# A change to a kernel

A Trainium2 kernel in raw Bass. Each change is traced through the code before it is run; then its result is given, and at the end why.

## The inputs

From the reference program:

~~~python
D_MODEL = 1024
BATCH = 1
SEQ = 512
DEPTH = 2
GRID_W = 64
CTX_LEN = 256
N_MIXERS = 2
BLK = 128
WINDOW = 128
ROPE_BASE = 10000.0
EPS = 1e-6
NEG_INF = -1e30
A_HEADS = 16
A_KV_HEADS = 4
A_GROUP = A_HEADS // A_KV_HEADS
A_HEAD_DIM = 64
A_WIDTH = A_HEADS * A_HEAD_DIM
A_KV_WIDTH = A_KV_HEADS * A_HEAD_DIM
A_IN = A_WIDTH + 2 * A_KV_WIDTH + A_WIDTH
B_HEADS = 16
B_NOPE = 64
B_ROPE = 32
B_V = 64
B_Q_RANK = 256
B_KV_RANK = 128
B_WIDTH = B_HEADS * B_V
B_IN = B_Q_RANK + B_KV_RANK + B_ROPE + B_WIDTH
CHUNK = 64
HEAD_DIM = 64
ROPE_THETA = 10000.0
A_Q_HEADS = (D_MODEL // 2) // HEAD_DIM
A_KV_HEADS_2 = A_Q_HEADS // 4
A_WINDOW = 128
A_PREV_CHUNKS = A_WINDOW // CHUNK
B_KEY_DIM = 128
B_VAL_DIM = 128
B_HEADS_2 = (D_MODEL // 2) // B_VAL_DIM
B_BLOCK = 32
C_HEADS = D_MODEL // HEAD_DIM
C_PREV_CHUNKS = 8
REL_CLIP = 128
D_FF = 2816
CONV_WIDTH = 3
A_Q_DIM = A_Q_HEADS * HEAD_DIM
A_KV_DIM = A_KV_HEADS_2 * HEAD_DIM
B_QK_DIM = B_HEADS_2 * B_KEY_DIM
ODD_IN = 3 * C_DIM
def setup_inputs(seed=0):
    out = dict(first_inputs(seed))
    for name, value in second_inputs(seed + 1).items():
        if name != "x":
            out[name + "_2"] = value
    return out
def setup_inputs(seed=0):
    import zlib
    import numpy as np
    out = dict(_drawn_inputs(seed))
    spreads = {}
    factors = {'norm_g_0': 4.621,
     'a_sinks_0': 8.0,
     'norm_g_1': 7.003,
     'b_q_norm_1': 8.0,
     'b_kv_norm_1': 4.59,
     'even_sinks_2': 8.0,
     'hgrn_norm_w_2': 3.477,
     'ffn_conv_b_2': 3.54}
    for name, (base, spread) in spreads.items():
        noise = np.random.default_rng([zlib.crc32(name.encode()), seed]).standard_normal(out[name].shape)
        drawn = base * np.exp(spread * noise) if base else spread * noise
        out[name] = __import__('jax').numpy.asarray(drawn.astype(out[name].dtype))
    for name, factor in factors.items():
        out[name] = (out[name] * factor).astype(out[name].dtype)
    return out
~~~

## The kernel

This version passes the check below. Parts that the changes do not touch are left out, as marked.

~~~python
from contextlib import ExitStack
import numpy as np
import concourse.bass as bass
from concourse import mybir
F32 = mybir.dt.float32
BF16 = mybir.dt.bfloat16
F32R = mybir.dt.float32r
U8 = mybir.dt.uint8
U32 = mybir.dt.uint32
ALU = mybir.AluOpType
ACT = mybir.ActivationFunctionType
AX_X = mybir.AxisListType.X
P = 128
D = 1024
KC = D // P
S = 512
C = 256
R = S + C
# ... lines 19 to 24 left out
HD = 64
# ... lines 26 to 44 left out
    def mark(self, *key):
        self.n += 1
        self.values[(self.name, key)] = self.n
        return self.sem, 1
# ... lines 49 to 53 left out
def build(nc, d, out, band_dram, values, final):
    ctx = ExitStack()
    with ctx:
        def sb(name, shape, dt=F32):
            return ctx.enter_context(nc.sbuf_tensor(name, shape, dt))
        def signal(name):
            return Signal(ctx.enter_context(nc.semaphore(name)), name, values, final)
        ps = ctx.enter_context(nc.psum_tensor("ps", [P, 8, 512], F32))
        base = {"free": 0}
        overlays = []
        def over(name, offset, floats, dt=F32):
            with nc.sbuf_tensor("pad_" + name, [P, max(offset, 1)], F32) if offset else ExitStack():
                with nc.sbuf_tensor(name, [P, floats], dt) as t:
                    overlays.append(offset + floats)
                    return t
        AR = 12288
        SQR = AR + 18688
        HH = over("HH", 0, KC * R, F32R)[:, :].rearrange("p (k r) -> p k r", r=R)
# ... lines 72 to 78 stand in the diff
        YT = over("YT", NT * D, NT * D)[:, :].rearrange("p (t c) -> p t c", c=D)
        GROW = over("GROW", 2 * NT * D, D)
        ARENA = over("ARENA", AR, 18688)
        SQ0 = over("SQ0", AR, KC * R)[:, :].rearrange("p (k r) -> p k r", r=R)
        SQ = over("SQ", SQR, 2 * R)[:, :].rearrange("p (a b) -> p a b", b=R)
        ACC = over("ACC", SQR + 2 * R, R)[:, :]
# ... lines 85 to 87 left out
        TMP = over("TMP", SQR, 4 * 512)[:, :].rearrange("p (a b) -> p a b", b=512)
        VR = over("VR", SQR, 4 * P)[:, :].rearrange("p (t c) -> p t c", c=P)
        HM = over("HM", SQR + 512, P)
        MROW = over("MROW", SQR + 3 * 512, 256)
        maskf = over("maskf", SQR + 1024, 512)[:, :]
        def arena_r(name, offset, n, width=S):
            return over(name, AR + offset, n * width, F32R)[:, :].rearrange("p (k r) -> p k r", r=width)
        a_oh, a_ol = arena_r("a_oh", 0, 8, R), arena_r("a_ol", 10752, 8, R)
        e_oh = [arena_r("e_oh0", 0, 4), arena_r("e_oh1", 7680, 4)]
# ... lines 97 to 102 stand in the diff
                over("a_q2_1", SQR, 2 * R, F32R)[:, :].rearrange("p (h r) -> p h r", r=R)]
        e_kh = over("e_kh", PK, 2 * S, F32R)[:, :].rearrange("p (j r) -> p j r", r=S)
        e_kl = arena_r("e_kl", 2048, 2)
        e_q2 = [over(f"e_q2_{i}", PK + (2 + 2 * i) * S, 2 * S, F32R)[:, :].rearrange("p (h r) -> p h r", r=S)
                for i in range(2)]
        o_kh, o_kl, o_q2 = [over(f"o_{n}", PK + 2 * i * S, 2 * S, F32R)[:, :].rearrange("p (b r) -> p b r", r=S)
                            for i, n in enumerate(("kh", "kl", "q2"))]
        o_bh, o_bl = arena_r("o_bh", 13312, 2), arena_r("o_bl", 12288, 2)
        f_h, f_l = arena_r("f_h", 0, 10), arena_r("f_l", 5120, 10)
# ... lines 112 to 117 stand in the diff
        WL = sb("WL", [P, SPLIT, SLOT], F32R)
        COL = sb("COL", [P, 4 * P])
        ROPE = sb("ROPE", [P, 2, 512])
# ... lines 121 to 136 left out
        STAT = sb("STAT", [P, 4, 8])
# ... lines 138 to 144 left out
        def part(a, n):
            return ARENA[:, a:a + n]
# ... lines 147 to 159 left out
        landed = [ctx.enter_context(nc.semaphore(f"landed{i}")) for i in range(RAW)]
        vecs_in = ctx.enter_context(nc.semaphore("vecs_in"))
        consts_in = ctx.enter_context(nc.semaphore("consts_in"))
        ada_in = [ctx.enter_context(nc.semaphore(f"ada_in{i}")) for i in range(4)]
        rows_in = ctx.enter_context(nc.semaphore("rows_in"))
        ext_in = ctx.enter_context(nc.semaphore("ext_in"))
        rope_in = [ctx.enter_context(nc.semaphore(f"rope_in{i}")) for i in range(3)]
        band_in = [ctx.enter_context(nc.semaphore(f"band_in{i}")) for i in range(2)]
        grow_in = ctx.enter_context(nc.semaphore("grow_in"))
        heads_in = ctx.enter_context(nc.semaphore("heads_in"))
        stored = ctx.enter_context(nc.semaphore("stored"))
# ... lines 171 to 202 left out
        for hf in range(2):
# ... lines 204 to 248 left out
        def ahead(act, key, more):
            upto = min(split_at[key] + more, len(split_keys) - 1)
            while split_done[0] <= upto:
# ... lines 252 to 255 left out
                nc.scalar.activation(parts_of(k)[0], raw_slot(k), ACT.Copy).then_inc(*split_hi.mark(k))
# ... lines 257 to 261 left out
        def claim(pe, b, *next_readers):
            for sgn, key in readers[b]:
                pe.wait_ge(*sgn[key])
            readers[b] = list(next_readers)
            return ps[:, b, :]
# ... lines 267 to 271 left out
        def t_bank(key):
            b = TB[turn["t"] % len(TB)]
            turn["t"] += 1
            values[("bank", key)] = b
            return b
        def bank(key):
            return ps[:, values.get(("bank", key), 0), :]
# ... lines 279 to 290 left out
        def sum_squares(pool, st, k, rows):
# ... lines 292 to 296 left out
            nc.gpsimd.tensor_tensor(ACC[:, 0:rows], SQ[:, 0, 0:rows] if k == 1 else ACC[:, 0:rows],
                                    SQ[:, k % 2, 0:rows], ALU.add).then_inc(*summed.mark(st, k))
# ... lines 299 to 339 left out
                        ins = nc.tensor.matmul(ps[32 * j:32 * j + 32, values[("bank", ("ss", "n0", a))], 0:n],
                                               ones[:, 0:32], SQ0[:, 4 * g + j, a:a + n], start=(g == 0), stop=(g == 1))
# ... lines 342 to 354 left out
                ins = nc.tensor.matmul(ps[32 * j:32 * j + 32, values[("bank", ("ss", st))], :], ones[:, 0:32],
                                       TMP[:, j, :], start=(g == 0), stop=(g == 1))
# ... lines 357 to 366 left out
        def late_parts_act(act, st, ready, w):
            for k in range(8):
# ... lines 369 to 373 left out
                nc.scalar.activation(TMP[:, k % 4, :], XC[:, k, 0:S], ACT.Square).then_inc(*squared.mark(st, k))
            act.wait_ge(*statted[st, 7])
            nc.scalar.activation(TMP[:, 0, :], bank(("ss", st)), ACT.Copy).then_inc(*act_out.mark("ss", st))
        def late_root_act(act, st, first):
# ... lines 378 to 382 left out
            nc.scalar.activation(R2B, bank(("rinv", st, 0)), ACT.Copy).then_inc(*act_out.mark("r2", st))
# ... lines 384 to 417 left out
            tl = A["jobs"][r]["tiles"][i]
            n = 2 * (A["at"](r, i) % 2)
            return ps[:, n:n + 2, :].rearrange("p a b -> p (a b)")[:, tl["off"]:tl["off"] + tl["n"] * P]
        def att_scores(pe, A, r, i):
# ... lines 422 to 429 left out
            for c0, w, lhs, rhs in job["tiles"][i]["parts"]:
                c0 += job["tiles"][i]["off"]
# ... lines 432 to 436 left out
            ins.then_inc(*scores_made.mark(A["name"], r, i))
        def att_max(dve, A, r, i):
# ... lines 439 to 441 left out
            dve.wait_ge(*scores_made[A["name"], r, i])
# ... lines 443 to 447 left out
            nc.vector.tensor_scalar(nb, MX[:, t % 4:t % 4 + 1], -A["scale"],
                                    NSINK[:, job["sink"]:job["sink"] + 1], ALU.mult, ALU.min)\
                .then_inc(*max_made.mark(A["name"], r, i))
        def att_exp(act, A, r, i):
# ... lines 452 to 454 left out
            if t >= 4:
                q, j = A["seq"][t - 4]
                act.wait_ge(*turned[A["name"], q, j, len(A["jobs"][q]["tiles"][j]["lots"]) - 1])
            nc.scalar.activation(PB[:, t % 4, 0:job["tiles"][i]["n"] * P], score_span(A, r, i), ACT.Exp,
                                 bias=NB[:, r % 4, i:i + 1], scale=A["scale"], accum_out=SUM[:, r % 4, i:i + 1])\
# ... lines 460 to 473 left out
        def att_spread(pe, A, r):
# ... lines 475 to 478 left out
            for i in range(A["jobs"][r]["nq"]):
                for h in (r - 1, r):
                    p0 = HD * (h % 2)
# ... lines 482 to 495 left out
            for g, (first, blks, eng) in enumerate(A["jobs"][r]["tiles"][i]["lots"]):
# ... lines 497 to 503 left out
        def att_keep(eng_name, A, r, i):
            for g, (first, blks, eng) in enumerate(A["jobs"][r]["tiles"][i]["lots"]):
# ... lines 506 to 517 left out
                else:
                    nc.scalar.activation(dst, src, ACT.Copy).then_inc(*pt_act.mark(*key))
        def att_pv(pe, A, r, q0, q1):
# ... lines 521 to 525 left out
                        for g, (first, blks, eng) in enumerate(A["jobs"][h]["tiles"][i]["lots"]):
                            pe.wait_ge(*(pt_dve if eng == "dve" else pt_act)[A["name"], h, i, g])
            for q in range(q0, q1):
                for h in (r - 1, r):
                    blk, a, z, v = A["jobs"][h]["pv"][q]
                    p0 = HD * (h % 2)
# ... lines 532 to 570 left out
        def att_act(act, A):
            for t in range(A["steps"]):
                r, i = att_at(A, t)
                q, j = att_at(A, t - 2)
                if q is not None:
# ... lines 576 to 585 stand in the diff
                    q = A["spread_at"][t]
                    g = A["gate"](A["jobs"][q])
                    pool.wait_ge(*bc_made[A["name"], q])
# ... lines 589 to 593 left out
        def pair_q_high(act, A, m, hh):
            p0, q2 = HD * hh, A["q2"][m % 2]
            if m >= 2:
                n = A["per"] * (m - 1) - 1
                act.wait_ge(*scores_made[A["name"], n, A["jobs"][n]["nq"] - 1])
            nc.scalar.activation(q2[p0:p0 + HD, hh, :], A["q"][p0:p0 + HD, m, :], ACT.Copy)\
                .then_inc(*act_out.mark("q2", A["name"], m, hh))
        def pair_q_low(dve, A, m, hh):
            p0, q2 = HD * hh, A["q2"][m % 2]
# ... lines 603 to 606 left out
        def pair_k_high(act, A, j):
            nc.scalar.activation(A["kh"][:, j, :], A["k"][:, j, :], ACT.Copy).then_inc(*act_out.mark("kh", A["name"], j))
        def pair_k_low(dve, A, j):
            dve.wait_ge(*act_out["kh", A["name"], j])
            nc.vector.tensor_tensor(A["kl"][:, j, :], A["k"][:, j, :], A["kh"][:, j, :].bitcast(F32), ALU.subtract)\
                .then_inc(*dve_out.mark("kl", A["name"], j))
        def pair_prep(A):
# ... lines 614 to 628 left out
            def wait(pe, r, i):
                if i == 0:
                    m = r // A["per"]
                    pe.wait_ge(*dve_out["q2", A["name"], m, r % 2])
                    pe.wait_ge(*dve_out["kl", A["name"], m // 2])
            A.update({"prep_act": act_step_, "prep_dve": dve_step_, "score_wait": wait})
# ... lines 635 to 660 left out
        swap8 = [i ^ 8 for i in range(32)]
# ... lines 662 to 664 left out
        def rope_products(dve, key, src, cos, sin, n, swap, made=act_out):
            kp = src.shape[0]
            dve.wait_ge(*made[("raw",) + key])
            nc.vector.stream_shuffle(TMP[0:kp, 2, 0:n], src, swap).then_inc(*dve_out.mark("swapped", *key))
            nc.vector.tensor_tensor(TMP[0:kp, 3, 0:n], src, cos, ALU.mult).then_inc(*dve_out.mark("cosed", *key))
            dve.wait_ge(*dve_out[("swapped",) + key])
            nc.vector.tensor_tensor(TMP[0:kp, 2, 0:n], TMP[0:kp, 2, 0:n], sin, ALU.mult)\
                .then_inc(*dve_out.mark("sinned", *key))
        def rope_sum(dve, key, dsts, n):
            dve.wait_ge(*dve_out[("sinned",) + key])
            for dst, p0, p1 in dsts:
                ins = nc.vector.tensor_tensor(dst, TMP[p0:p1, 2, 0:n], TMP[p0:p1, 3, 0:n], ALU.add)
            ins.then_inc(*dve_out.mark("roped", *key))
            dve.wait_ge(*dve_out[("roped",) + key])
        raw = [TMP[:, 0, :], TMP[:, 1, :]]
        raw_user = {}
        a_q = part(0, 6144).rearrange("p (m r) -> p m r", r=R)
        a_k = part(6144, 3072).rearrange("p (j r) -> p j r", r=R)
        a_v = part(9216, 1536).rearrange("p (t n) -> p t n", n=256)
        a_g = part(10752, 6144).rearrange("p (m r) -> p m r", r=R)
        b_v = part(0, 6144).rearrange("p (t n) -> p t n", n=1024)
# ... lines 686 to 695 stand in the diff
        e_qb = part(3584, 2048).rearrange("p (m r) -> p m r", r=S)
        e_f = part(5632, 2048).rearrange("p (m r) -> p m r", r=S)
        e_kk = part(7680, 2048).rearrange("p (m r) -> p m r", r=S)
        e_cum = part(9728, 2048).rearrange("p (m r) -> p m r", r=S)
        e_kd = part(11776, 2048).rearrange("p (m r) -> p m r", r=S)
        e_gb = part(13824, 2048).rearrange("p (m r) -> p m r", r=S)
# ... lines 702 to 715 left out
        def tile(n, parts, lots, off=0):
            return {"n": n, "parts": parts, "lots": lots, "off": off}
        def a_jobs():
            jobs = []
            for m in range(8):
                for seg in ("lat", "ctx"):
                    for hh in range(2):
                        p0, kv = HD * hh, m // 2
                        kh, kl = a_kh[:, kv, :], a_kl[:, kv, :]
                        v = lambda blk: a_v[:, blk, kv * HD:(kv + 1) * HD]
                        tiles = []
# ... lines 727 to 749 left out
        def two_parts(dve, hi, lo, src, done):
            chain(dve, dve_step, nc.vector.tensor_copy(hi, src))
            nc.vector.tensor_tensor(lo, src, hi.bitcast(F32), ALU.subtract).then_inc(*o_made.mark(*done))
# ... lines 753 to 755 left out
        def a_keep(dve, job, r):
            m, seg = job["pair"]
            r0, nr = (0, S) if seg == "lat" else (S, C)
# ... lines 759 to 765 left out
        def a_parts_pool(pool, job):
# ... lines 767 to 769 left out
            r0, nr = (0, S) if seg == "lat" else (S, C)
            g = a_gate(job)
            pool.wait_ge(*dve_out["a scaled", m, seg])
            nc.gpsimd.tensor_copy(a_oh[:, m, r0:r0 + nr], g).then_inc(*pool_out.mark("a high", m, seg))
# ... lines 774 to 802 left out
        def a_fill_dve(dve, t):
# ... lines 804 to 816 left out
            if r < len(fillers):
                key = ("ada",) + fillers[r]
                dve.wait_ge(*grouped[key])
                if fillers[r][2] == 0:
                    if r:
                        dve.wait_ge(*grouped["mods", *fillers[r - KC][:2]])
# ... lines 823 to 827 left out
        ATT_A = pair_prep(finish_att({"name": "A", "jobs": a_jobs(), "scale": HD ** -0.5, "keep_o": a_keep, "parts_pool": a_parts_pool,
# ... lines 829 to 834 left out
                                      "q": a_q, "k": a_k, "q2": a_q2, "kh": a_kh, "kl": a_kl}))
        def b_jobs():
            jobs = []
            for m in range(16):
# ... lines 839 to 847 stand in the diff
            return jobs
        def b_gate(job):
            return b_g[:, job["pair"][0], :]
        def b_keep(dve, job, r):
# ... lines 852 to 896 stand in the diff
                            "score_wait": b_wait})
        def e_jobs():
            jobs = []
            for m in range(4):
                for hh in range(2):
                    p0, kv = HD * hh, m // 2
                    v = lambda blk: e_v[:, blk, kv * HD:(kv + 1) * HD]
                    tiles = []
# ... lines 905 to 928 left out
        def o_jobs():
            jobs = []
            for m in range(16):
                p0 = HD * (m % 2)
                tiles = []
# ... lines 934 to 944 left out
        def o_prep_act(act, m, i):
            p0 = HD * (m % 2)
            o0 = HD - p0
            if i == 0:
                if m >= 2:
                    act.wait_ge(*scores_made["O", m - 2, 3])
# ... lines 951 to 956 left out
        def o_prep_dve(dve, m, i):
            p0 = HD * (m % 2)
# ... lines 959 to 974 left out
        ATT_O = finish_att({"name": "O", "jobs": o_jobs(), "scale": 1.0, "keep_o": o_keep, "score_wait": o_wait,
# ... lines 976 to 1003 left out
        def gpsimd_program(pool):
            pool.dma_start(ROPE[:, :, :], d["k_rope_a"]).then_inc(rope_in[0], 16)
# ... lines 1006 to 1022 left out
            pool.wait_ge(*dve_out["roped", "aq", 7])
            pool.dma_start(ROPE[:, :, :], d["k_rope_b"]).then_inc(rope_in[1], 16)
            for m in range(8):
                split_low(pool, split_keys[split_at["a_o", m] + 2])
                sum_squares(pool, "n1", m, R)
            pool.wait_ge(*x_made["ao", 7, "ctx"])
            pool.dma_start(b_ukv, d["b_w_ukv_1"]).then_inc(heads_in, 16)
# ... lines 1030 to 1036 stand in the diff
            split_low(pool, ("e_gb", 3))
            pool.wait_ge(*o_made["E", (3, "lat")])
            for m in range(8):
                split_low(pool, split_keys[split_at["e_o", m] + 2])
# ... lines 1041 to 1048 left out
            for m in range(16):
                if m >= 2:
                    pool.wait_ge(*scores_made["O", m - 2, 3])
# ... lines 1052 to 1057 left out
                nc.gpsimd.tensor_tensor(o_bl[:, m % 2, :], o_band[:, m % 2, :], o_bh[:, m % 2, :].bitcast(F32),
                                        ALU.subtract).then_inc(*pool_out.mark("band low", m))
# ... lines 1060 to 1071 left out
        def split_low(pool, key):
            while low_done[0] <= split_at[key]:
# ... lines 1074 to 1077 left out
                nc.gpsimd.tensor_tensor(lo, raw_slot(k), hi.bitcast(F32), ALU.subtract).then_inc(*split_lo.mark(k))
# ... lines 1079 to 1081 left out
        def tensor_program(pe):
# ... lines 1083 to 1091 left out
            for t in range(6):
                for hf in range(2):
# ... lines 1094 to 1099 left out
                    ins.then_inc(*x_turned.mark(t, hf))
# ... lines 1101 to 1106 left out
                    ins = nc.tensor.matmul(ps[32 * g:32 * g + 32, values[("bank", "ada0")], :], SIL[:, k, :],
                                           ada0(k)[:, 512 * g:512 * (g + 1)], start=(k == 0), stop=(k == 7))
# ... lines 1109 to 1208 left out
        def mixer_a_pe(pe):
# ... lines 1210 to 1218 left out
            pe.wait_ge(*dve_out["roped", "aq", 7])
            pe.wait_ge(*act_out["ag", 7, "ctx"])
# ... lines 1221 to 1224 left out
        def mixer_b_pe(pe):
# ... lines 1226 to 1230 left out
            for m in range(8):
                lin(pe, "bg", ("b_g", m), m, h_at, LAT, lambda m, s: (act_out, ("bg", m)))
                if m == 1:
                    norm_stats(pe, "nkv", 1, 6, 2)
                    norm_stats(pe, "nq", 2, 4, 1)
                if m == 2:
# ... lines 1237 to 1256 stand in the diff
            for m in range(8):
                lin(pe, "bo", ("b_o", m), m, lambda r0, nr: lambda k: b_g[:, k, r0:r0 + nr], LAT,
                    lambda m, s: (x_made, ("bo", m)), split=False,
                    ready=(lambda k: o_made["B", (k, "lat")]) if m == 0 else None)
        def even_pe(pe):
# ... lines 1262 to 1278 left out
            pe.wait_ge(*dve_out["roped", "eq", 3])
# ... lines 1280 to 1321 left out
                        ins = nc.tensor.matmul(ps[:, values[("bank", ("gd", n, q))], t * P:(t + 1) * P], g_ke[rows, t, :],
                                               e_i[rows, t, n * P:(n + 1) * P], start=True, stop=True,
                                               tile_position=(32 * q, 0))
# ... lines 1325 to 1345 left out
        def turn_y(pe, m):
            b = lin_bank(("yt", m))
            claim(pe, b, (dve_out, ("yt", m)))
            pe.wait_ge(*dve_out["part", 1, 2, m])
# ... lines 1350 to 1352 left out
        def ffn_pe(pe, l):
            before, after = ("s02", "s03") if l == 0 else ("s12", "s13")
            for what, i in ffn_order():
# ... lines 1356 to 1369 left out
                if l == 1 and i == 2:
                    for t in range(NT):
                        for hf in range(2):
# ... lines 1373 to 1377 left out
                            ins.then_inc(*x_turned.mark("out", t, hf))
# ... lines 1379 to 1416 left out
        def scalar_program(act):
# ... lines 1418 to 1464 left out
            nc.scalar.activation(mrow0, bank("ada0"), ACT.Copy).then_inc(*act_out.mark("mrow0"))
# ... lines 1466 to 1468 left out
            for m in range(2):
                copy_out(act, raw[m % 2], ("ak", m, "lat"), ("raw", "ak", m))
                act.wait_ge(*grouped["ak", m, "ctx"])
# ... lines 1472 to 1481 left out
            for m in range(8):
                act.wait_ge(*dve_out["roped", "aq", m - 2] if m >= 2 else dve_out["roped", "ak", m])
# ... lines 1484 to 1491 left out
            act.wait_ge(*dve_out["roped", "aq", 7])
# ... lines 1493 to 1497 left out
            for m in range(8):
                act.wait_ge(*x_made["ao", m, "ctx"])
# ... lines 1500 to 1503 left out
            for s, r0, nr in BOTH:
                copy_out(act, b_ckv[:, r0:r0 + nr], ("ckv", 0, s), ("ckv", s))
            ahead(act, ("b_ckv", 0), 3)
            act.wait_ge(*grouped["kr", 0, "lat"])
# ... lines 1508 to 1516 stand in the diff
                ahead(act, ("b_cq", m), 3)
            act.wait_ge(*dve_out["krs"])
            norm_act(act, "nkv", 1, lambda k: b_ckv, lambda k: act_out["cq", 1], R)
            norm_sqrt(act, "nkv", 1, 6)
            norm_act(act, "nq", 2, lambda k: b_cq[:, k, :], lambda k: act_out["cq", k], S)
            act.wait_ge(*diag_made["nkv"])
            norm_sqrt(act, "nq", 2, 4)
            for m in range(8):
# ... lines 1525 to 1534 stand in the diff
            ahead(act, ("e_f", 0), 2)
            late_parts_act(act, "s00", lambda k: x_made["nf", k], 0)
            ahead(act, ("e_f", 0), 4)
# ... lines 1538 to 1554 left out
            for i in range(2):
                ahead(act, ("e_i", i, 0), 2)
                for t in range(4):
                    copy_out(act, e_i[:, t, i * 256:(i + 1) * 256], (f"ei{i}", t), (f"ei{i}", t),
                             scale=STAT[:, 1, t:t + 1])
# ... lines 1560 to 1608 left out
        def hgrn_act_gates(act):
# ... lines 1610 to 1612 left out
            for n in range(4):
                act.wait_ge(*dve_out["lc", n])
                nc.scalar.activation(e_qb[:, n, :], e_cum[:, n, :], ACT.Exp).then_inc(*act_out.mark("ec", n))
                nc.scalar.activation(e_kd[:, n, :], e_cum[:, n, :], ACT.Exp, scale=-1.0).then_inc(*act_out.mark("enc", n))
# ... lines 1617 to 1630 left out
        def ffn_act(act, l):
# ... lines 1632 to 1639 left out
            def high(m):
# ... lines 1641 to 1643 left out
                nc.scalar.activation(f_h[:, m % 10, :], f_e[:, m % 2, :], ACT.Copy).then_inc(*act_out.mark("fh", l, m))
            for what, i in ffn_order():
# ... lines 1646 to 1650 left out
                else:
# ... lines 1652 to 1656 left out
                    for m in range(8):
                        if i == 2:
                            act.wait_ge(*dve_out["part", l, 2, m])
                            norm_square(act, after, m, y_of[after][:, m, :], S)
                        ahead(act, ("down", l, i, m), 2)
        def vector_program(dve):
# ... lines 1663 to 1681 left out
            nc.vector.tensor_tensor(LB[:, 2, :], l1, LB[:, 0, :], ALU.subtract).then_inc(*dve_out.mark("lbd"))
# ... lines 1683 to 1715 left out
            normed_parts(dve, "n1", 1)
            dve.wait_ge(rope_in[1], 16)
            dve.wait_ge(*act_out["kr", "lat"])
# ... lines 1719 to 1727 stand in the diff
                ins = nc.vector.scalar_tensor_tensor(b_ckv[:, a:a + n], b_ckv[:, a:a + n], col("b_kv_norm_1", 0),
                                                     bank(("rinv", "nkv", a // P))[:, 0:n], ALU.mult, ALU.mult)
            ins.then_inc(*dve_out.mark("ckvn"))
            dve.wait_ge(*rinv_made["nkv", 4])
            norm_recip(dve, "nq", 4)
            dve.wait_ge(*rinv_made["nq", 0])
            for k in range(2):
# ... lines 1735 to 1745 stand in the diff
            dve.wait_ge(*rinv_made["nf", 0])
            for k in range(9):
                if k < 8:
# ... lines 1749 to 1799 left out
        def normed_parts(dve, st, l=None, w=None):
            dve.wait_ge(*rinv_made[st, 0 if l is None else 4])
# ... lines 1802 to 1849 left out
        def even_dve(dve):
# ... lines 1851 to 1866 left out
            for n in range(4):
                dve.wait_ge(*act_out["ef", n])
                nc.vector.tensor_scalar(e_f[:, n, :], e_f[:, n, :], LB[:, 5, n:n + 1], LB[:, 4, n:n + 1],
                                        ALU.mult, ALU.add).then_inc(*dve_out.mark("f0", n))
# ... lines 1871 to 1955 left out
        def ffn_dve(dve, l):
            cw, cb = f"conv_w{l}", "ffn_conv_b_2"
            y = y_of["s03" if l == 0 else "s13"]
            def conv(m):
# ... lines 1960 to 1968 left out
                nc.vector.scalar_tensor_tensor(c[:, 2:S], u[:, 0:S - 2], col(cw, m), c[:, 2:S],
                                               ALU.mult, ALU.add).then_inc(*dve_out.mark("conv", l, m))
# ... lines 1971 to 1975 left out
            def low(m):
                dve.wait_ge(*act_out["fh", l, m])
                nc.vector.tensor_tensor(f_l[:, m % 10, :], f_e[:, m % 2, :], f_h[:, m % 10, :].bitcast(F32),
                                        ALU.subtract).then_inc(*dve_out.mark("fa", l, m))
            for what, i in ffn_order():
# ... lines 1981 to 1991 left out
                for m in range(8):
# ... lines 1993 to 1998 left out
                    else:
                        dve.wait_ge(*dve_out["part", l, i - 1, m])
                        ins = nc.vector.tensor_tensor(y[:, m, :], src, y[:, m, :], ALU.add)
                    ins.then_inc(*dve_out.mark("part", l, i, m))
# ... lines 2003 to 2019 left out
def rope_tables():
    def axial(rot_dim):
# ... lines 2022 to 2027 left out
        return np.cos(ang).T, np.sin(ang).T
    ca, sa = axial(64)
    cb, sb_ = axial(32)
    p = np.arange(P)
    s16 = np.where(p % 32 < 16, -1.0, 1.0)[:, None].astype(np.float32)
    s8 = np.where(np.arange(32) % 16 < 8, -1.0, 1.0)[:, None].astype(np.float32)
# ... lines 2034 to 2042 stand in the diff
    e = np.stack([np.cos(ang)[at], np.sin(ang)[at] * s16], 1).astype(np.float32)
    return a.astype(np.float32), b, e.astype(np.float32)
def constants():
    a, b, e = rope_tables()
    rot = np.zeros((P, 2, P), np.float32)
    r = np.arange(P)
# ... lines 2049 to 2066 left out
def lay_out(inputs):
    a = {n: np.ascontiguousarray(v) for n, v in inputs.items()}
    for n in ("c", "c_ctx", "norm_g_0", "ada_b_0", "norm_g_1", "ada_b_1", "b_q_norm_1", "b_kv_norm_1",
              "final_g", "norm_w_2", "hgrn_lb_logits_2", "hgrn_norm_w_2", "ffn_conv_b_2"):
        a[n] = a[n].reshape(-1, P)
    cols = np.arange(a["even_w_in_2"].shape[2])
# ... lines 2073 to 2078 stand in the diff
    a.update(constants())
    return a
def program(nc, arrays, values, final):
# ... lines 2082 to 2095 left out
~~~

## The check

Each version is built for the chip and then run in the instruction-level simulator with its race detector on. The run must end, and the outputs must be finite and agree with the reference within bounds. A version can fail by a data race, a semaphore race, a deadlock, NaN or inf, wrong values, a read of memory that it has not written, or a refusal by the build. The simulator fills memory that was never written with NaN and refuses most reads of bytes that still belong to an earlier tile.

## Change 1, to the kernel above

~~~diff
--- before.py
+++ after.py
@@ -72,7 +72,6 @@
         HL = over("HL", KC * R, KC * R, F32R)[:, :].rearrange("p (k r) -> p k r", r=R)
         PB = over("PB", 0, 4 * R)[:, :].rearrange("p (t n) -> p t n", n=R)
         PT0, PT1 = [over(f"PT{i}", 4 * R + i * 6 * S, 6 * S)[:, :].rearrange("p (b q) -> p b q", q=S) for i in range(2)]
-        BQ = over("BQ", KC * R + 6 * S, 4 * S)[:, :].rearrange("p (b r) -> p b r", r=S)
         GB = over("GB", 0, 5120)
         ADA = over("ADA", 0, 6 * 2 * D)
         OUTB = over("OUTB", 0, NT * D)
@@ -97,6 +96,9 @@
         e_ol = [arena_r("e_ol0", 9728, 4), arena_r("e_ol1", 11776, 4)]
         o_oh, o_ol = arena_r("o_oh", 0, 8), arena_r("o_ol", 4096, 8)
         PK = KC * R + 6 * S
+        b_qh, b_ql = [over(n, PK + 2 * i * S, 2 * S, F32R)[:, :].rearrange("p (b r) -> p b r", r=S)
+                      for i, n in enumerate(("b_qh", "b_ql"))]
+        b_rh, b_rl = [over(n, PK + (4 + i) * S, S, F32R)[:, :] for i, n in enumerate(("b_rh", "b_rl"))]
         a_kh = over("a_kh", PK, 4 * R, F32R)[:, :].rearrange("p (j r) -> p j r", r=R)
         a_kl = arena_r("a_kl", 6144, 4, R)
         a_q2 = [arena_r("a_q2_0", 16896, 2, R),
@@ -112,6 +114,9 @@
         ctx.enter_context(nc.sbuf_tensor("regions", [P, max(overlays)], F32))
         XC = sb("XC", [P, KC, R])
         raww = sb("raww", [P, RAW, SLOT])
+        with nc.sbuf_tensor("b_kk", [P, 4 * R], F32R) as t:
+            b_kk = t[:, :].rearrange("p (b r) -> p b r", r=R)
+            b_kh, b_kl = b_kk[:, 0:2, :], b_kk[:, 2:4, :]
         WH = sb("WH", [P, SPLIT, SLOT], F32R)
         with nc.sbuf_tensor("PT2", [P, 6 * S], F32) as t:
             PT = [PT0, PT1, t[:, :].rearrange("p (b q) -> p b q", q=S)]
@@ -576,10 +581,10 @@
                     att_keep("act", A, q, j)
                 if r is not None:
                     att_exp(act, A, r, i)
+                if r is not None and "prep_act" in A and r + 1 < len(A["jobs"]):
+                    A["prep_act"](act, r + 1, i)
                 if t in A["spread_at"]:
                     att_spread_keep(act, A, A["spread_at"][t])
-                if r is not None and "prep_act" in A and r + 1 < len(A["jobs"]):
-                    A["prep_act"](act, r + 1, i)
         def att_pool(pool, A):
             for t in range(A["steps"]):
                 if t in A["spread_at"]:
@@ -686,10 +691,10 @@
         b_g = part(6144, 4096).rearrange("p (m r) -> p m r", r=S)
         b_cq = part(10240, 1024).rearrange("p (m r) -> p m r", r=S)
         b_ckv = part(11264, 768)
-        b_k = part(12032, 1536).rearrange("p (b r) -> p b r", r=R)
+        b_kr = b_kraw = part(12032, 768)
+        b_qraw = part(12800, 512)
         b_ukv = part(13568, 2048)
         b_uq = part(15616, 3072).rearrange("p (k n) -> p k n", n=1536)
-        b_raw, b_q = BQ[:, 0:2, :], BQ[:, 2:4, :]
         e_q = part(0, 2048).rearrange("p (m r) -> p m r", r=S)
         e_k = part(2048, 1024).rearrange("p (m r) -> p m r", r=S)
         e_v = part(3072, 512).rearrange("p (t n) -> p t n", n=P)
@@ -839,9 +844,10 @@
                 p0 = HD * (m % 2)
                 tiles = []
                 for i in range(NT):
-                    q = b_q[0:96, m % 2, i * P:(i + 1) * P]
-                    k = b_k[0:96, m % 2, :]
-                    tiles.append(tile(6, [(0, 512, q, k[:, 0:512]), (512, 256, q, k[:, 512:768])],
+                    qh, ql = (b[0:96, m % 2, i * P:(i + 1) * P] for b in (b_qh, b_ql))
+                    kh, kl = (b[0:96, m % 2, :] for b in (b_kh, b_kl))
+                    tiles.append(tile(6, [(a, w, q, k[:, a:a + w]) for a, w in ((0, S), (S, C))
+                                          for q, k in ((qh, kh), (ql, kh), (qh, kl))],
                                       [(0, [0, 1, 2], "dve"), (3, [3, 4, 5], "act")]))
                 pv = [(b, 0, S, b_v[:, b, m * HD:(m + 1) * HD]) for b in range(6)]
                 jobs.append({"nq": NT, "tiles": tiles, "pv": pv, "sink": None, "p0": p0, "pair": (m // 2, "lat")})
@@ -852,45 +858,126 @@
             g = b_gate(job)
             dve.wait_ge(*gated["B", r])
             nc.vector.tensor_tensor(g, ps[:, 7, :], g, ALU.mult).then_inc(*o_made.mark("B", job["pair"]))
-        def b_prep_pe(pe, m, i):
+        def b_keys_up(pe, p, n):
+            a, w = ((0, S), (S, C))[n]
+            b = t_bank(("bk", p, n))
+            claim(pe, b, (act_out, ("kraw", p, n)))
+            nc.tensor.matmul(ps[:, b, 0:w], b_ukv[:, p * P:(p + 1) * P], b_ckv[:, a:a + w],
+                             start=True, stop=True).then_inc(*grouped.mark("bk", p, n))
+        def b_queries_up(pe, p):
+            b = t_bank(("bq", p))
+            claim(pe, b, (act_out, ("qraw", p)))
+            for k in range(2):
+                ins = nc.tensor.matmul(ps[:, b, :], b_uq[:, k, p * P:(p + 1) * P], b_cq[:, k, :],
+                                       start=(k == 0), stop=(k == 1))
+            ins.then_inc(*grouped.mark("bq", p))
+        def b_rope_up(pe, g):
+            b = t_bank(("br", g))
+            claim(pe, b, (act_out, ("raw", "br", g)))
+            for k in range(2):
+                ins = nc.tensor.matmul(ps[:, b, :], b_uq[:, k, 1024 + g * P:1024 + (g + 1) * P], b_cq[:, k, :],
+                                       start=(k == 0), stop=(k == 1))
+            ins.then_inc(*grouped.mark("br", g))
+        def b_keys_raw(act, p, n):
+            a, w = ((0, S), (S, C))[n]
+            act.wait_ge(*grouped["bk", p, n])
+            if p:
+                act.wait_ge(*dve_out["bkl", 2 * p - 1])
+            nc.scalar.activation(b_kraw[:, a:a + w], bank(("bk", p, n))[:, 0:w], ACT.Copy).then_inc(*act_out.mark("kraw", p, n))
+        def b_queries_raw(act, p):
+            act.wait_ge(*grouped["bq", p])
+            if p:
+                act.wait_ge(*dve_out["bql", 2 * p - 1])
+            nc.scalar.activation(b_qraw, bank(("bq", p)), ACT.Copy, scale=96 ** -0.5).then_inc(*act_out.mark("qraw", p))
+        def b_rope_raw(act, g):
+            act.wait_ge(*grouped["br", g])
+            if g:
+                act.wait_ge(*dve_out["brl", g - 1])
+            nc.scalar.activation(raw[1], bank(("br", g)), ACT.Copy, scale=96 ** -0.5)\
+                .then_inc(*act_out.mark("raw", "br", g))
+        def b_rope_high(act, g):
+            act.wait_ge(*dve_out["roped", "br", g])
+            if g:
+                act.wait_ge(*act_out["bqr", 4 * g - 1])
+            nc.scalar.activation(b_rh, raw[1], ACT.Copy).then_inc(*act_out.mark("brh", g))
+        def b_rope_low(dve, g):
+            dve.wait_ge(*act_out["brh", g])
+            if g:
+                dve.wait_ge(*dve_out["bqrl", 4 * g - 1])
+            nc.vector.tensor_tensor(b_rl, raw[1], b_rh.bitcast(F32), ALU.subtract).then_inc(*dve_out.mark("brl", g))
+        def b_keys_high(act, h):
+            p0 = HD * (h % 2)
+            act.wait_ge(*act_out["kraw", h // 2, 1])
+            if h >= 2:
+                act.wait_ge(*scores_made["B", h - 2, 3])
+            nc.scalar.activation(b_kh[0:HD, h % 2, :], b_kraw[p0:p0 + HD, :], ACT.Copy).then_inc(*act_out.mark("bkh", h))
+        def b_queries_high(act, h):
+            p0, r0 = HD * (h % 2), 32 * (h % 4)
+            act.wait_ge(*act_out["qraw", h // 2])
+            nc.scalar.activation(b_qh[0:HD, h % 2, :], b_qraw[p0:p0 + HD, :], ACT.Copy).then_inc(*act_out.mark("bqh", h))
+            act.wait_ge(*act_out["brh", h // 4])
+            nc.scalar.activation(b_qh[HD:96, h % 2, :], b_rh[r0:r0 + 32, :].bitcast(F32), ACT.Copy)\
+                .then_inc(*act_out.mark("bqr", h))
+        def b_keys_low(dve, h):
+            p0 = HD * (h % 2)
+            dve.wait_ge(*act_out["bkh", h])
+            nc.vector.tensor_tensor(b_kl[0:HD, h % 2, :], b_kraw[p0:p0 + HD, :], b_kh[0:HD, h % 2, :].bitcast(F32),
+                                    ALU.subtract).then_inc(*dve_out.mark("bkl", h))
+        def b_queries_low(dve, h):
+            p0, r0 = HD * (h % 2), 32 * (h % 4)
+            dve.wait_ge(*act_out["bqh", h])
+            nc.vector.tensor_tensor(b_ql[0:HD, h % 2, :], b_qraw[p0:p0 + HD, :], b_qh[0:HD, h % 2, :].bitcast(F32),
+                                    ALU.subtract).then_inc(*dve_out.mark("bql", h))
+            dve.wait_ge(*dve_out["brl", h // 4])
+            nc.vector.tensor_copy(b_ql[HD:96, h % 2, :], b_rl[r0:r0 + 32, :].bitcast(F32))\
+                .then_inc(*dve_out.mark("bqrl", h))
+        def b_prep_pe(pe, n, i):
+            h = n - 1
+            p, g = h // 2 + 1, h // 4 + 1
+            if h % 2 == 0 and h < 14:
+                if i == 2:
+                    b_keys_up(pe, p, 0)
+                if i == 3:
+                    b_keys_up(pe, p, 1)
+            if h % 2 and h < 15 and i == 0:
+                b_queries_up(pe, p)
+            if h % 4 == 1 and h < 13 and i == 1:
+                b_rope_up(pe, g)
+        def b_prep_act(act, n, i):
+            h = n - 1
+            p, g = h // 2 + 1, h // 4 + 1
+            if h % 2 and h < 15 and i == 0:
+                b_queries_raw(act, p)
             if i == 0:
-                b = t_bank(("bq", m))
-                claim(pe, b, (act_out, ("raw", "bq", m)))
-                for k in range(2):
-                    ins = nc.tensor.matmul(ps[0:96, b, :], b_uq[:, k, m * 96:(m + 1) * 96], b_cq[:, k, :],
-                                           start=(k == 0), stop=(k == 1))
-                ins.then_inc(*grouped.mark("bq", m))
-            elif i < 3:
-                a, n = ((0, S), (S, C))[i - 1]
-                b = t_bank(("bk", m, a))
-                claim(pe, b, (act_out, ("bk", m, a)))
-                nc.tensor.matmul(ps[0:HD, b, 0:n], b_ukv[:, m * P:m * P + HD], b_ckv[:, a:a + n],
-                                 start=True, stop=True).then_inc(*grouped.mark("bk", m, a))
-        def b_prep_act(act, m, i):
-            if i == 0:
-                act.wait_ge(*grouped["bq", m])
-                if m >= 2:
-                    act.wait_ge(*dve_out["roped", "bq", m - 2])
-                nc.scalar.activation(b_raw[0:96, m % 2, :], bank(("bq", m))[0:96, :], ACT.Copy, scale=96 ** -0.5)\
-                    .then_inc(*act_out.mark("raw", "bq", m))
-            elif i < 3:
-                a, n = ((0, S), (S, C))[i - 1]
-                act.wait_ge(*grouped["bk", m, a])
-                if m >= 2:
-                    act.wait_ge(*scores_made["B", m - 2, 3])
-                nc.scalar.activation(b_k[0:HD, m % 2, a:a + n], bank(("bk", m, a))[0:HD, 0:n], ACT.Copy)\
-                    .then_inc(*act_out.mark("bk", m, a))
-        def b_prep_dve(dve, m, i):
+                b_keys_high(act, n)
             if i == 1:
-                rope_products(dve, ("bq", m), b_raw[0:96, m % 2, :], ROPE[0:96, 0, :], ROPE[0:96, 1, :], S, swap8)
-            elif i == 2:
-                if m >= 2:
-                    dve.wait_ge(*scores_made["B", m - 2, 3])
-                rope_sum(dve, ("bq", m), [(b_q[0:96, m % 2, :], 0, 96)], S)
+                b_queries_high(act, n)
+            if h % 2 == 0 and h < 14:
+                if i == 2:
+                    b_keys_raw(act, p, 0)
+                if i == 3:
+                    b_keys_raw(act, p, 1)
+            if h % 4 == 1 and h < 13 and i == 1:
+                b_rope_raw(act, g)
+            if h % 4 == 2 and h < 14 and i == 2:
+                b_rope_high(act, g)
+        def b_prep_dve(dve, n, i):
+            h = n - 1
+            g = h // 4 + 1
+            if i == 1:
+                b_keys_low(dve, n)
+            if i == 2:
+                b_queries_low(dve, n)
+            if h % 4 == 1 and h < 13 and i == 3:
+                rope_products(dve, ("br", g), raw[1], ROPE[:, 0, :], ROPE[:, 1, :], S, swap8)
+            if h % 4 == 2 and h < 14 and i == 0:
+                rope_sum(dve, ("br", g), [(raw[1], 0, P)], S)
+            if h % 4 == 2 and h < 14 and i == 3:
+                b_rope_low(dve, g)
         def b_wait(pe, r, i):
             if i == 0:
-                pe.wait_ge(*act_out["bk", r, S])
-                pe.wait_ge(*dve_out["roped", "bq", r])
+                pe.wait_ge(*act_out["bqr", r])
+                pe.wait_ge(*dve_out["bqrl", r])
         ATT_B = finish_att({"name": "B", "jobs": b_jobs(), "scale": 1.0, "keep_o": b_keep, "gate": b_gate,
                             "bc": BC, "bc_free": lambda r: gated["B", r],
                             "prep_pe": b_prep_pe, "prep_act": b_prep_act, "prep_dve": b_prep_dve,
@@ -1030,7 +1117,7 @@
             pool.dma_start(b_uq, d["b_w_uq_1"].rearrange("(k p) n -> p k n", p=P)).then_inc(heads_in, 16)
             split_low(pool, ("b_g", 7))
             att_pool(pool, ATT_B)
-            pool.wait_ge(*dve_out["roped", "bq", 15])
+            pool.wait_ge(*dve_out["roped", "br", 3])
             pool.dma_start(ROPE[:, :, :], d["k_rope_e"]).then_inc(rope_in[2], 16)
             for m in range(8):
                 sum_squares(pool, "nf", m, S)
@@ -1237,20 +1324,22 @@
                     norm_spread(pe, "nkv", 6, (dve_out, ("ckvn",)))
                 if m == 3:
                     norm_spread(pe, "nq", 4, (dve_out, ("cqn", 1)))
-            wkv = b_ukv.rearrange("p (h n) -> p h n", n=P)
             pe.wait_ge(heads_in, 32)
             pe.wait_ge(*dve_out["ckvn"])
+            pe.wait_ge(*dve_out["cqn", 1])
+            b_rope_up(pe, 0)
+            b_keys_up(pe, 0, 0)
+            b_keys_up(pe, 0, 1)
             for t in range(6):
                 for hf in range(2):
                     b = lin_bank(("bv", t, hf))
                     claim(pe, b, (act_out if hf else dve_out, ("bv", t, hf)))
-                    nc.tensor.matmul(ps[:, b, :], b_ckv[:, t * P:(t + 1) * P], wkv[:, hf * 8:hf * 8 + 8, HD:P],
+                    nc.tensor.matmul(ps[:, b, :], b_ckv[:, t * P:(t + 1) * P], b_ukv[:, 1024 + hf * 512:1024 + (hf + 1) * 512],
                                      start=True, stop=True).then_inc(*grouped.mark("bv", t, hf))
-            pe.wait_ge(*dve_out["cqn", 1])
-            for i in range(4):
-                b_prep_pe(pe, 0, i)
-            pe.wait_ge(*dve_out["krs"])
-            pe.wait_ge(*act_out["kr", "ctx"])
+                if t == 0:
+                    b_queries_up(pe, 0)
+            pe.wait_ge(*act_out["krh"])
+            pe.wait_ge(*dve_out["krl"])
             pe.wait_ge(*act_out["bv", 5, 1])
             pe.wait_ge(*dve_out["bv", 5, 0])
             att_pe(pe, ATT_B)
@@ -1508,9 +1597,8 @@
             nc.scalar.activation(raw[0][96:P, :], bank(("kr", 0, "lat"))[96:P, :], ACT.Copy)\
                 .then_inc(*act_out.mark("kr", "lat"))
             act.wait_ge(*grouped["kr", 0, "ctx"])
-            for j in range(2):
-                ins = nc.scalar.activation(b_k[64:96, j, S:R], bank(("kr", 0, "ctx"))[96:P, 0:C], ACT.Copy)
-            ins.then_inc(*act_out.mark("kr", "ctx"))
+            nc.scalar.activation(b_kr[64:96, S:R], bank(("kr", 0, "ctx"))[96:P, 0:C], ACT.Copy)\
+                .then_inc(*act_out.mark("kr", "ctx"))
             ahead(act, ("b_kr", 0), 3)
             for m in range(2):
                 copy_out(act, b_cq[:, m, :], ("cq", m, "lat"), ("cq", m))
@@ -1525,10 +1613,25 @@
                 copy_out(act, b_g[:, m, :], ("bg", m, "lat"), ("bg", m), ACT.Silu)
                 if m < 7:
                     ahead(act, ("b_g", m), min(3, 7 - m))
+            act.wait_ge(*dve_out["krs"])
+            act.wait_ge(*act_out["kr", "ctx"])
+            for i in range(2):
+                ins = nc.scalar.activation(b_kh[HD:96, i, :], b_kr[HD:96, :], ACT.Copy)
+            ins.then_inc(*act_out.mark("krh"))
+            b_rope_raw(act, 0)
+            act.wait_ge(*dve_out["krl"])
+            b_keys_raw(act, 0, 0)
+            b_keys_raw(act, 0, 1)
             for t in range(6):
                 copy_out(act, b_v[:, t, 512:1024], ("bv", t, 1), ("bv", t, 1))
-            for i in range(4):
-                b_prep_act(act, 0, i)
+                if t == 0:
+                    b_queries_raw(act, 0)
+                if t == 1:
+                    b_rope_high(act, 0)
+                if t == 3:
+                    b_keys_high(act, 0)
+                if t == 4:
+                    b_queries_high(act, 0)
             att_act(act, ATT_B)
             norm_act(act, "nf", 8, lambda k: XC[:, k, 0:S], lambda k: x_made["bo", k], S)
             norm_sqrt(act, "nf", 8, 4)
@@ -1719,9 +1822,8 @@
             chain(dve, dve_step, nc.vector.stream_shuffle(TMP[96:P, 2, :], raw[0][96:P, :], swap8))
             nc.vector.tensor_tensor(TMP[96:P, 2, :], TMP[96:P, 2, :], ROPE[96:P, 1, :], ALU.mult)
             chain(dve, dve_step, nc.vector.tensor_tensor(TMP[96:P, 3, :], raw[0][96:P, :], ROPE[96:P, 0, :], ALU.mult))
-            for j in range(2):
-                ins = nc.vector.tensor_tensor(b_k[64:96, j, 0:S], TMP[96:P, 2, :], TMP[96:P, 3, :], ALU.add)
-            ins.then_inc(*dve_out.mark("krs"))
+            nc.vector.tensor_tensor(b_kr[64:96, 0:S], TMP[96:P, 2, :], TMP[96:P, 3, :], ALU.add)\
+                .then_inc(*dve_out.mark("krs"))
             norm_recip(dve, "nkv", 6)
             for a, n in ((0, S), (S, C)):
                 dve.wait_ge(*rinv_made["nkv", a // P])
@@ -1735,11 +1837,21 @@
                 nc.vector.scalar_tensor_tensor(b_cq[:, k, :], b_cq[:, k, :], col("b_q_norm_1", k),
                                                bank(("rinv", "nq", 0)), ALU.mult, ALU.mult)\
                     .then_inc(*dve_out.mark("cqn", k))
+            dve.wait_ge(*act_out["krh"])
+            for i in range(2):
+                ins = nc.vector.tensor_tensor(b_kl[HD:96, i, :], b_kr[HD:96, :], b_kh[HD:96, i, :].bitcast(F32),
+                                              ALU.subtract)
+            ins.then_inc(*dve_out.mark("krl"))
+            rope_products(dve, ("br", 0), raw[1], ROPE[:, 0, :], ROPE[:, 1, :], S, swap8)
+            rope_sum(dve, ("br", 0), [(raw[1], 0, P)], S)
             for t in range(6):
                 dve.wait_ge(*grouped["bv", t, 0])
                 nc.vector.tensor_copy(b_v[:, t, 0:512], bank(("bv", t, 0))).then_inc(*dve_out.mark("bv", t, 0))
-            for i in range(4):
-                b_prep_dve(dve, 0, i)
+                if t == 3:
+                    b_rope_low(dve, 0)
+                if t == 4:
+                    b_keys_low(dve, 0)
+            b_queries_low(dve, 0)
             att_dve(dve, ATT_B)
             residual(dve, "bo", LAT, 1)
             norm_recip(dve, "nf", 4)
@@ -2034,9 +2146,7 @@
     a = np.stack([np.tile(ca, (2, 1)), np.tile(sa, (2, 1)) * s16], 1)
     sb_ = sb_ * s8
     b = np.zeros((P, 2, S), np.float32)
-    b[0:64, 0] = 1.0
-    b[64:96, 0], b[64:96, 1] = cb, sb_
-    b[96:128, 0], b[96:128, 1] = cb, sb_
+    b[:, 0], b[:, 1] = np.tile(cb, (4, 1)), np.tile(sb_, (4, 1))
     inv = np.float32(10000.0) ** (-np.arange(0, 64, 2, dtype=np.float32) / np.float32(64))
     ang = (np.arange(S, dtype=np.float32)[:, None] * inv[None, :]).T
     at = E_ORDER[p % 64] % 32
@@ -2073,6 +2183,9 @@
     for head in range(10):
         cols[64 * head:64 * head + 64] = 64 * head + E_ORDER
     a["even_w_in_2"] = np.ascontiguousarray(a["even_w_in_2"][:, :, cols])
+    for n, k in (("b_w_uq_1", 96), ("b_w_ukv_1", P)):
+        w = a[n].reshape(-1, 16, k)
+        a[n] = np.concatenate([w[:, :, 0:64].reshape(len(w), -1), w[:, :, 64:k].reshape(len(w), -1)], 1)
     w = a.pop("ffn_conv_w_2")
     a["conv_w0"], a["conv_w1"] = w[0].reshape(-1, P), w[1].reshape(-1, P)
     a["odd_rel_bias_rev"] = np.ascontiguousarray(a.pop("odd_rel_bias_2")[0][:, ::-1])
~~~

### Trace

1. Hunks in the diff's order:
   - `BQ` goes.
   - `b_qh`, `b_ql` (2*S each) and `b_rh`, `b_rl` (S each) are laid from `PK`, all F32R.
   - `b_kk` (4*R) is opened and closed ahead of `WH`; it gives `b_kh`, `b_kl`.
   - `att_act` runs `prep_act` before `att_spread_keep`.
   - In the arena, `b_k` becomes `b_kr = b_kraw` (768) and `b_qraw` (512).
   - `b_jobs` makes three products per score region.
   - The B prep functions are rewritten in pairs of heads and groups of four rope heads, with marks `bk`, `bq`, `br`, `kraw`, `qraw`, `brh`, `brl`, `bkh`, `bkl`, `bqh`, `bql`, `bqr`, `bqrl`.
   - The ROPE reload waits on `("roped","br",3)`.
   - The PE, Act and DVE preludes of mixer B change (`krh`, `krl`).
   - The rope table is tiled over 128 rows.
   - `b_w_uq_1` and `b_w_ukv_1` are reordered on the host.

2. Overlay offsets. `PK` = 8*768 + 6*512 = 9216. `b_qh` is 9216..10240, `b_ql` 10240..11264, `b_rh` 11264..11776, `b_rl` 11776..12288. `AR` is 12288, so nothing reaches the arena. `PB` ends at 3072, `PT0` at 6144, `PT1` at 9216. `HL` spans 6144..12288: could PE still read it when `b_rh` is written? The first such write is `b_rope_high(act, 0)`, after the Act loop has copied out all eight `b_g` groups, and those copies follow PE's use of `HL`. That closes.

3. `b_kk` and `WH`. The `with` releases 3072 floats, and `WH` takes the same start. Is a split weight still live there? The Act prefetch is `ahead(act, ("b_g", m), min(3, 7 - m))` only for m < 7, so it stops at `b_g` 7. The first write, `b_kh[HD:96, i, :]`, comes after the `b_g` 7 copy on Act. `b_o` uses `split=False`, and the next printed `ahead`, for `e_f`, follows `norm_act(act, "nf", ...)`, which needs `x_made["bo", k]`. The old uses and the new do not meet in time.

4. Arena. `b_kraw` is 12032..12800, `b_qraw` 12800..13312, `b_ukv` starts at 13568. `b_kr` shares bytes with `b_kraw`: Act reads it for `krh`, DVE for `krl`, and Act runs `act.wait_ge(*dve_out["krl"])` before `b_keys_raw(act, 0, 0)`. No overwrite comes early.

5. Weights and tables. For `b_w_uq_1` 16*64 = 1024 nope columns come first, then 16*32 = 512 rope columns; `b_uq[:, k, p*P:(p+1)*P]` takes heads 2p and 2p+1, and `1024 + g*P` takes rope of heads 4g..4g+3, found again at `r0 = 32 * (h % 4)`. For `b_w_ukv_1` values begin at 1024, as the `bv` matmul reads. The scale 96**-0.5 is on both `qraw` and `raw br`. The kr rope still reads rows 96..127, whose table values stay the same. The numbers agree.

6. Score parts. Regions (0,512) and (512,256) each get (qh,kh), (ql,kh), (qh,kl), F32R on both sides and 96 rows. The start and stop flags stand in left-out lines 432 to 436, so no finding rests on them.

7. The loop by hand. At r = 0, n = 1, h = 0: Act `bkh` 1 at i=0, `bqh` 1 at i=1, then `b_keys_raw(1, 0)` at i=2 waiting for `bkl` 1, which DVE makes at i=1. At r = 1, h = 1: PE makes `bq` 1 and `br` 1; Act `qraw` 1 waits for `bql` 1, made at r=0 i=2; DVE forms the rope products at i=3. At r = 2: DVE `rope_sum` at i=0, Act `brh` 1 at i=2 waiting for `bqr` 3, issued at i=1; DVE `brl` 1 at i=3 waiting for `bqrl` 3 from i=2. Middle, h = 9: g = 3, the last rope group, so mark `("roped","br",3)` exists for Pool. Last, h = 14: n = 15, keys and queries of head 15 only. `b_keys_high(n)` waits `scores_made["B", n-2, 3]` before overwriting slot n%2, and DVE follows through `bkh` and `bqh`. No cycle shows in these waits.

8. `raw[1]` is `TMP[:, 1, :]`, SQR+512..1024, inside `SQ`. Squares for `nq` are finished before `b_rope_raw(act, 0)`, since Act has passed `norm_sqrt(act, "nq", 2, 4)`. Where `BC` lies is left out, so its relation to `raw[1]` is not decided.

9. Operand legality of the new DVE instructions. `krl`: `b_kr[HD:96]` and `b_kh[HD:96]` both start at 64. `b_rope_low`: both inputs start at 0. `rope_products` and `rope_sum`: all start at 0. `b_queries_low`'s `tensor_copy` has one input. The Act copies that shift partitions, such as `b_kraw[p0:p0 + HD]` to `b_kh[0:HD]`, have one tensor input.

10. That leaves `b_keys_low`: `nc.vector.tensor_tensor(b_kl[0:HD, h % 2, :], b_kraw[p0:p0 + HD, :], b_kh[0:HD, h % 2, :].bitcast(F32), ALU.subtract)` with `p0 = HD * (h % 2)`. For h = 0 the inputs start at 0 and 0. For h = 1, p0 = 64: the first input starts at partition 64 and the second at 0, both in SBUF. Is that allowed? The Trainium skill's page "VectorE: DVE Perf Modes" states that the compiler back end compares the start partitions of the SBUF inputs of `tensor_tensor` and refuses the instruction, error NCC_IBIR297, when they differ. The bitcast changes dtype only, not the partition.

11. Does anything keep the odd heads from this path? `b_prep_dve` calls `b_keys_low(dve, n)` at i == 1 for n = r+1, so n = 1, 3, ..., 15 all take p0 = 64. `b_queries_low` does the same with `b_qraw[p0:p0 + HD, :]` against `b_qh[0:HD, ...]`. That is sixteen such instructions, emitted unconditionally. The replaced code had no such pair: its rope operated on `b_raw[0:96]`, ROPE rows 0:96 and TMP rows 0:96, all from 0, and its kr products all from 96.

12. Were such an instruction to run, the same page describes a possible hang with a later Vector instruction whose second read interface shares a quadrant. The build comes earlier.

13. Weighing: layouts, weights and waits hold on the printed lines. The certain fault, met before any run, is the odd-head subtraction with SBUF inputs starting at partitions 64 and 0. The forecast is a refusal by the build.

Verdict before the run: the build refuses it (chance of passing: 7 in 100).

### Result

The version passed the check. It also gave the right result on a Trainium2 chip.

## Why change 1 passed

A near version failed with a data race:

~~~text
RaceCondition: Single-core race (core 0)
WRITE(b_rh) without proper synchronization with prior op READ(b_rh) which is Activation instruction #482, but this WRITE is only synchronized with Activation instructions through #479.
Prior Instruction I-14219 : ACT Activation wait:S[act_out]>=111 out=[dt.float32r@b_qh_set+66048:[[1024, 32], [1, 512]]] in=[dt.float32@b_rh_set+49152:[[512, 32], [1, 512]], 0, 1, 0] func=ActivationFunctionType.Copy  update:S[act_out]++1
Current Instruction I-14229 : ACT Activation wait:S[dve_out]>=172 out=[dt.float32r@b_rh_set:[[512, 128], [1, 512]]] in=[dt.float32@TMP_set+512:[[2048, 128], [1, 512]], 0, 1, 0] func=ActivationFunctionType.Copy  update:S[act_out]++1
~~~

From that version to this one:

~~~diff
--- before.py
+++ after.py
@@ -898,7 +898,11 @@
         def b_rope_high(act, g):
             act.wait_ge(*dve_out["roped", "br", g])
+            if g:
+                act.wait_ge(*act_out["bqr", 4 * g - 1])
             nc.scalar.activation(b_rh, raw[1], ACT.Copy).then_inc(*act_out.mark("brh", g))
         def b_rope_low(dve, g):
             dve.wait_ge(*act_out["brh", g])
+            if g:
+                dve.wait_ge(*dve_out["bqrl", 4 * g - 1])
             nc.vector.tensor_tensor(b_rl, raw[1], b_rh.bitcast(F32), ALU.subtract).then_inc(*dve_out.mark("brl", g))
         def b_keys_high(act, h):
~~~

The easiest break is the single buffer `b_rh`, shared by every rope group. `b_rope_high(act, g)` rewrites all 128 rows, while `b_queries_high(act, h)` reads `b_rh[r0:r0 + 32, :]` for the previous group's four heads. For g = 1, the read for head 3 is issued at r = 2, i = 1 and the write at r = 2, i = 2, both on the scalar engine. The near version's message rejects issue order there: the write is "only synchronized with Activation instructions through #479", but the read is #482. Its read offset 49152 is row 96, so h % 4 = 3, the last head of a group; its output starts in row 64 of slot 1.

The line that closes it is `act.wait_ge(*act_out["bqr", 4 * g - 1])`. The marks count upward on one semaphore, so reaching head 4g-1's value covers the group's earlier reads too. `dve.wait_ge(*dve_out["bqrl", 4 * g - 1])` does the same for `b_rl`; without it alone, not run. The rule comes from the message: a rewrite by an Activation instruction must be synchronised with the last read by an earlier Activation instruction, even on one engine. Both waits are satisfiable: `bqr` 3 is issued at i = 1 and `bqrl` 3 at i = 2, ahead of their waiters at i = 2 and i = 3.

The trace in hindsight. The forecast was wrong. Step 10 failed: from `b_kraw[p0:p0 + HD, :]` at partition 64 against `b_kh[0:HD, ...]` at 0 it concluded that the build refuses, relying on the Trainium skill's statement of NCC_IBIR297. The operands were read correctly and the sixteen count holds, but this version was built and gave the right result on the chip. The page and the result disagree here; the reason is not shown.

Step 12 left the page's hang clause untested. In `b_queries_low` the next Vector instruction is the copy from `b_rl[r0:r0 + 32, :]`; for odd h it starts at 32 or 96, while the subtraction's first input starts at 64, so by the page's model it is held and ends that exposure. After `b_keys_low`, the followers are not all printed.

Step 7 quoted both deciding waits, but asked only whether they deadlock, never which overwrite they prevent.

To carry over. When a change makes one buffer serve successive groups, find the last read of the old group and the wait that orders the rewrite after it, even when both are on the same engine.
